# A change to a kernel

A Trainium2 kernel in raw Bass. Each change is traced through the code before it is run; then its result is given, and at the end why.

## The inputs

From the reference program:

~~~python
D_MODEL = 1024
BATCH = 1
SEQ = 1024
DEPTH = 1
DEC_BATCH = 1
DEC_SEQ = 64
PAST_LEN = 128
CHUNK = 64
SB_HEADS = 8
SB_HEAD_DIM = 128
SB_WIDTH = SB_HEADS * SB_HEAD_DIM
Q_BLOCK = 128
HG_HEADS = 8
HG_KEY_DIM = 128
HG_VAL_DIM = 128
HG_KEY_WIDTH = HG_HEADS * HG_KEY_DIM
HG_VAL_WIDTH = HG_HEADS * HG_VAL_DIM
HG_BLOCK = CHUNK // 4
LB_FLOOR = 1e-30
N_EXPERTS = 64
TOP_K = 8
N_GROUPS = 8
TOPK_GROUPS = 4
D_EXPERT = 256
D_SHARED = 256
ROUTE_SCALE = 2.5
EXPERT_BLOCK = 128
NEG_BIG = -1e9
ALPHA = (2 * DEPTH) ** 0.25
BETA = (8 * DEPTH) ** -0.25
LN_EPS = 1e-5
RMS_EPS = 1e-6
IN_SPLITS = (SB_WIDTH, SB_WIDTH, SB_WIDTH, HG_KEY_WIDTH, HG_KEY_WIDTH, HG_VAL_WIDTH, HG_VAL_WIDTH, D_MODEL, D_MODEL)
IN_WIDTH = sum(IN_SPLITS)
kernel_name = "stickbreak_hgrn2_moe_deepnorm_stream"
F32 = jnp.float32
_drawn_inputs = setup_inputs
def setup_inputs(seed: int = 0) -> dict:
    key = jax.random.key(seed)
    ks = jax.random.split(key, 24)
    def nrm(k, shape, scale):
        return jax.random.normal(k, shape, F32) * scale
    col_scale = jnp.asarray(np.concatenate(
        [np.full((s,), BETA if i in (2, 5) else 1.0, np.float32) for i, s in enumerate(IN_SPLITS)]))
    return {
        "x_prompt": nrm(ks[0], (BATCH, SEQ, D_MODEL), 1.0),
        "x_sample": nrm(ks[1], (DEC_BATCH, DEC_SEQ, D_MODEL), 1.0),
        "cache_sb_k": nrm(ks[2], (DEPTH, DEC_BATCH, PAST_LEN, SB_HEADS, SB_HEAD_DIM), 1.0),
        "cache_sb_v": nrm(ks[3], (DEPTH, DEC_BATCH, PAST_LEN, SB_HEADS, SB_HEAD_DIM), BETA),
        "state_hgrn": nrm(ks[4], (DEPTH, DEC_BATCH, HG_HEADS, HG_KEY_DIM, HG_VAL_DIM), 0.5),
        "ln_in_g": 1.0 + nrm(ks[5], (D_MODEL,), 0.02),
        "ln_in_b": nrm(ks[6], (D_MODEL,), 0.02),
        "w_in": nrm(ks[7], (DEPTH, D_MODEL, IN_WIDTH), D_MODEL ** -0.5) * col_scale,
        "w_out": nrm(ks[8], (DEPTH, SB_WIDTH, D_MODEL), SB_WIDTH ** -0.5 * BETA),
        "hg_norm": 1.0 + nrm(ks[9], (DEPTH, HG_VAL_DIM), 0.02),
        "hg_lb_logits": nrm(ks[10], (DEPTH, HG_KEY_WIDTH), 0.1),
        "ln1_g": 1.0 + nrm(ks[11], (DEPTH, D_MODEL), 0.02),
        "ln1_b": nrm(ks[12], (DEPTH, D_MODEL), 0.02),
        "w_router": nrm(ks[13], (DEPTH, D_MODEL, N_EXPERTS), D_MODEL ** -0.5),
        "router_bias": nrm(ks[14], (DEPTH, N_EXPERTS), 0.01),
        "w_exp_gate": nrm(ks[15], (DEPTH, N_EXPERTS, D_MODEL, D_EXPERT), D_MODEL ** -0.5),
        "w_exp_up": nrm(ks[16], (DEPTH, N_EXPERTS, D_MODEL, D_EXPERT), D_MODEL ** -0.5),
        "w_exp_down": nrm(ks[17], (DEPTH, N_EXPERTS, D_EXPERT, D_MODEL), D_EXPERT ** -0.5 * BETA),
        "w_sh_gate": nrm(ks[18], (DEPTH, D_MODEL, D_SHARED), D_MODEL ** -0.5),
        "w_sh_up": nrm(ks[19], (DEPTH, D_MODEL, D_SHARED), D_MODEL ** -0.5),
        "w_sh_down": nrm(ks[20], (DEPTH, D_SHARED, D_MODEL), D_SHARED ** -0.5 * BETA),
        "ln2_g": 1.0 + nrm(ks[21], (DEPTH, D_MODEL), 0.02),
        "ln2_b": nrm(ks[22], (DEPTH, D_MODEL), 0.02),
    }
def setup_inputs(seed=0):
    import zlib
    import numpy as np
    out = dict(_drawn_inputs(seed))
    spreads = {}
    factors = {'cache_sb_k': 3.578, 'state_hgrn': 8.0, 'hg_norm': 3.02, 'ln2_g': 2.749, 'ln2_b': 2.828}
    for name, (base, spread) in spreads.items():
        noise = np.random.default_rng([zlib.crc32(name.encode()), seed]).standard_normal(out[name].shape)
        drawn = base * np.exp(spread * noise) if base else spread * noise
        out[name] = __import__('jax').numpy.asarray(drawn.astype(out[name].dtype))
    for name, factor in factors.items():
        out[name] = (out[name] * factor).astype(out[name].dtype)
    return out
~~~

## The kernel

This version passes the check below. Parts that the changes do not touch are left out, as marked.

~~~python
from contextlib import ExitStack
import concourse.bass as bass
import numpy as np
from concourse import mybir
F32 = mybir.dt.float32
I32 = mybir.dt.int32
U32 = mybir.dt.uint32
F32R = mybir.dt.float32r
ACT = mybir.ActivationFunctionType
ALU = mybir.AluOpType
AX = mybir.AxisListType
P = 128
D = 1024
KT = D // P
SEQ, DEC, PAST = 1024, 64, 128
T = SEQ + DEC
NT = (T + P - 1) // P
HEADS = 8
NE, NGRP, TOPG, TOPK = 64, 8, 4, 8
EPG = NE // NGRP
FE = 256
# ... lines 22 to 28 left out
LN2 = float(np.log(2.0))
CAP = 192
LOW = 64
LATE = 1 << 16
# ... lines 33 to 38 stand in the diff
          if n * (LEAST + 1) <= T * TOPK)
SLOTS = NE * CAP + OVB * P
LEVELS = [1, 2, 4, 8, 16, 32, 64]
NL = len(LEVELS)
CHUNKS = [(0, 368), (368, 368), (736, 352)]
(C_SQ, C_SK, C_SV, C_HQ, C_HF, C_HI, C_HG, C_GS, C_GH) = range(0, 9 * D, D)
def rows(t):
    return P if t < NT - 1 else T - P * (NT - 1)
# ... lines 47 to 55 left out
class Phase:
    def __init__(self, nc, names, software_dma=()):
        self.nc, self.stack = nc, ExitStack()
        self.sems = [self.stack.enter_context(nc.semaphore(n)) for n in names.split()]
        self.queued = [self.sems[names.split().index(n)] for n in software_dma]
    def __enter__(self):
        self.block_ctx = self.nc.Block()
        return self.block_ctx.__enter__(), self.sems
    def __exit__(self, *a):
# ... lines 65 to 69 left out
        numbers = sorted(s.num for s in self.sems)
# ... lines 71 to 92 left out
def build(nc, a, o):
    ctx = ExitStack()
    with ctx:
        def sb(name, shape, dt=F32):
            return ctx.enter_context(nc.sbuf_tensor(name, shape, dt))
# ... lines 98 to 100 left out
        h2_d = dram("h2_d", [T, D])
        mT_d = dram("mT_d", [P, HEADS, T])
        ps = ctx.enter_context(nc.psum_tensor("ps", [P, 8, 512], F32))
        ident = sb("ident", [P, P])
        ones = sb("ones", [P, P])
        st = sb("st", [P, 2, 20])
        before = sb("before", [P, P])
        place, order = sb("place", [P, NE]), sb("order", [P, NE], I32)
        tok_d = dram("tok_d", [SLOTS, 2], U32)
        plan_d = dram("plan_d", [OVB + 1, 1], I32)
        gates_d = dram("gates_d", [T, NE])
        only_d = dram("only_d", [OVB, NE])
        ys_d = dram("ys_d", [T, D])
        dest_d = dram("dest_d", [P, NT, TOPK], U32)
        picks_d = dram("picks_d", [P, NT, TOPK], U32)
        pairs_d = dram("pairs_d", [P, NT * TOPK * 2], U32)
        step_d, limit_d = dram("step_d", [P, NE]), dram("limit_d", [P, NE])
        def first_experts(stack, suffix):
# ... lines 119 to 125 stand in the diff
        mix_ctx = ExitStack()
        def msb(name, shape, dt=F32):
            return mix_ctx.enter_context(nc.sbuf_tensor(name, shape, dt))
        xT = [msb(name, [P, KT, T], F32R) for name in ("xTh", "xTl")]
        woh, wol = (x[:, :, 0:D] for x in xT)
        with ExitStack() as c2:
            trir = c2.enter_context(nc.sbuf_tensor("trir", [P, 2, P], F32R))
            cap = c2.enter_context(nc.sbuf_tensor("cap", [P, P], F32))
            masks = c2.enter_context(nc.sbuf_tensor("masks", [P, NL + 1, P], F32))
            lbc = c2.enter_context(nc.sbuf_tensor("lbc", [P, 4, HEADS], F32))
            small = c2.enter_context(nc.sbuf_tensor("small", [P, 2], F32))
            mixer(nc, a, o, xn_d, st, xT, woh, wol, ps, ident, ones, before, trir, cap, masks, lbc, small, mT_d)
        with Phase(nc, " ".join((SHARED_SEMAPHORES, BRIDGE_SEMAPHORES, EXPERT_SEMAPHORES))) as (block, sems):
            ns, nb = len(SHARED_SEMAPHORES.split()), len(BRIDGE_SEMAPHORES.split())
            bridge(nc, block, sems[:ns], sems[ns:ns + nb], a, ps, ident, ones, before, st, woh, wol, mT_d, xn_d, h2_d, ys_d, tok_d, plan_d,
                   gates_d, only_d, dest_d, picks_d, pairs_d, step_d, limit_d, place, order, early)
# ... lines 142 to 151 stand in the diff
def constants(nc, ident, ones, before):
    with Phase(nc, "set_up") as (block, (set_up,)):
        @block.gpsimd
        def _(pool):
            pool.memset(ident[:, :], 0.0).then_inc(set_up, 1)
# ... lines 157 to 164 left out
class Weights:
    def __init__(self, nc, name):
        self.nc, self.name = nc, name
    def __enter__(self):
        self.stack = ExitStack()
        self.raw = self.stack.enter_context(self.nc.sbuf_tensor(self.name + "_raw", [P, 2, KT, P], F32))
# ... lines 171 to 189 left out
class MixerSteps:
    def __init__(self):
        self.list, self.groups, self.last, self.at = [], [], [], {}
        first = sum(([("hq", 0, i), ("v", 0, i)] for i in range(3)), [])
# ... lines 194 to 216 left out
        for n, (kind, _, _) in enumerate(self.list):
# ... lines 218 to 223 left out
        return sum((self.three(k, h) for k in ("hq", "v", "q", "k", "V", "K")), []) + [("X", h, 0)]
# ... lines 225 to 235 left out
    def wait_evacuated(self, eng, sems, kind, h, n=3):
# ... lines 237 to 242 left out
def mixer(nc, a, o, xn_d, st, xT, woh, wol, ps, ident, ones, before, trir, cap, masks, lbc, small, mT_d):
    S = MixerSteps()
    UN = attention_units()
# ... lines 246 to 253 left out
    with ExitStack() as c:
        def sb(name, shape, dt=F32):
            return c.enter_context(nc.sbuf_tensor(name, shape, dt))
# ... lines 257 to 269 left out
        with ExitStack() as entry_only:
            xr = entry_only.enter_context(nc.sbuf_tensor("xr_m", [P, 4, D], F32))
            g_in, b_in = (entry_only.enter_context(nc.sbuf_tensor(n + "_m", [P, D], F32)) for n in ("g_in", "b_in"))
# ... lines 273 to 276 left out
        with Phase(nc, "arrived0 arrived1 rounded split mm_done act_read dve_read hn_in ck_in cv_in s_in v_out k_out s_out m_out "
# ... lines 278 to 289 left out
            x_in, x_out = (xr0, xr1, xr2, xr3), (xs0, xs1, xs2, xs3)
# ... lines 291 to 332 left out
            def _(sp):
# ... lines 334 to 363 left out
                def x_load(t):
# ... lines 365 to 368 left out
                    src = a["x_prompt"][0, t * P:t * P + m, :] if t < NT - 1 else a["x_sample"][0, :, :]
# ... lines 370 to 424 left out
            def _(pe):
                def fill(span):
                    for n in range(*span):
# ... lines 428 to 450 left out
                        else:
                            if i == 0:
                                S.wait_evacuated(pe, read, {"V": "v", "I": "hi", "K": "k"}[kind], h)
                            src = kT if kind == "K" else rT
# ... lines 455 to 458 left out
                def attention(h):
                    u0 = NU * h
                    def scores(n):
                        bank, j, qa, wd, c0, dg, first, last = UN[n]
# ... lines 463 to 601 left out
            def _(act):
# ... lines 603 to 694 left out
                def hgrn(h):
# ... lines 696 to 712 left out
                    lo, hi = S.hgrn[h][0]
# ... lines 714 to 788 left out
            def _(dve):
# ... lines 790 to 908 left out
                def hgrn(h):
# ... lines 910 to 944 left out
                    def state(cn):
# ... lines 946 to 957 left out
                        src, dst = (cn % 2, (cn + 1) % 2) if cn < NT - 1 else (2, 3)
# ... lines 959 to 962 left out
                    lo, hi = S.hgrn[h][0]
# ... lines 964 to 1003 left out
                def low(t):
                    for b in range(2):
                        dve.wait_ge(x_high, 2 * t + b + 1)
                        dst, src = turned_tile(xT[1], t, b)
# ... lines 1008 to 1051 left out
            def _(pool):
# ... lines 1053 to 1176 left out
                    attention(h)
                    hgrn(h)
SHARED_SEMAPHORES = "kept yo0 yo1 xi0 xi1 stored0 stored1 y_left y_right x_clear tab_s"
BRIDGE_SEMAPHORES = ("r_in par_in m_in0 m_in1 x_in0 x_in1 m_high m_low mm_done sum_done dve_s var_ready root_ready scaled y_ready t_done h_copied "
# ... lines 1181 to 1190 stand in the diff
            return c.enter_context(nc.sbuf_tensor(name, shape, dt))
        mT = sb("mTo", [P, 2, HEADS, P])
        mh, ml = (sb(n, [P, 2, HEADS, P], F32R) for n in ("mTh", "mTl"))
        gcol, bcol = sb("gcol1", [P, D]), sb("bcol1", [P, D])
        y = sb("y1", [P, 2, D])
        xT = sb("h2T", [P, KT, T])
        wr, rb = sb("wr", [P, KT, NE]), sb("rb", [P, NE])
        wg, wu, wd = sb("swg", [P, KT, FE]), sb("swu", [P, KT, FE]), sb("swd", [P, 2, D])
        hT, sl, ys = sb("shT", [P, 2, T]), sb("ssl", [P, 2, 368]), sb("ys", [P, 2, D])
        gates, chosen = sb("gates", [P, NT, NE]), sb("chosen", [P, NT, NE])
        picks = sb("picks", [P, NT, TOPK], U32)
# ... lines 1202 to 1205 left out
        earlier = sb("earlier", [P, NGRP, NGRP])
        rank, top, tot = sb("rank", [P, 3, NGRP]), sb("top", [P, 8]), sb("tot", [P, 2])
        only = sb("only", [P, NE])
        fill = sb("fill", [P, 2 * FILL], U32)
        tokens = sb("tokens", [P, NT], U32)
# ... lines 1211 to 1216 stand in the diff
        hot, prod = sb("hot", [P, TOPK, NE]), sb("prod_", [P, TOPK, NE])
        pf, df = sb("pf", [P, TOPK]), sb("df", [P, TOPK])
        one64 = sb("one64", [P, NE])
        plan, planf = sb("plan", [P, 2], I32), sb("planf", [P, 2])
        tie_col, key_col, place_col = (sb(n, [P, 1]) for n in ("tie_col", "key_col", "place_col"))
        tie, key, more, fewer, room, limit = (hot[:, k, :] for k in range(6))
        OB, TB, RB, POS, G, U = (0, 1), 2, 4, 5, 6, 7
        NUM, BASE, STEP, _ = (num[:, k, :] for k in range(4))
        gu = [(f, ci) for ci in range(3) for f in range(2)]
        down = [(t, b) for t in range(NT) for b in range(2)]
        kept, yo0, yo1, xi0, _, stored0, stored1, y_left, y_right, x_clear, tab_s = both
        (r_in, par_in, m_in0, m_in1, x_in0, x_in1, m_high, m_low, mm_done, sum_done, dve_s, var_ready, root_ready,
         scaled, y_ready, t_done, h_copied, r_done, s_done, chosen_done, routed, pos_done, slot_read, dest_done, sent,
         filled, w_in, g_done, u_done, sl_done, h_done, d_done, pooled, cnt_done, ranked, ordered, planned, early_in,
         tb_in, tb_f, tbT_done) = sems
        x_in, m_in, stored, y_out = (x_in0, x_in1), (m_in0, m_in1), (stored0, stored1), (yo0, yo1)
# ... lines 1233 to 1235 left out
        def _(sp):
# ... lines 1237 to 1241 left out
            def x_load(t):
# ... lines 1243 to 1246 left out
                sp.dma_start(y[:m, t % 2, :], xn_d[t * P:t * P + m, :]).then_inc(x_in[t % 2], 16)
# ... lines 1248 to 1255 left out
            sp.wait_ge(pooled, 4)
# ... lines 1257 to 1292 left out
        def _(pe):
# ... lines 1294 to 1399 left out
            positions(NT - 1)
            counts()
            gate_up(5)
            shared(5)
# ... lines 1404 to 1412 stand in the diff
        def _(dve):
            ch = Chain(dve, dve_s)
            def sums(t):
                m = rows(t)
                stt = st[:m, t % 2, :]
                dve.wait_ge(x_in[t % 2], 16 * (t // 2 + 1))
# ... lines 1419 to 1436 left out
            def route(t):
# ... lines 1438 to 1440 left out
                if t == 0:
                    dve.wait_ge(pooled, 9)
# ... lines 1443 to 1515 left out
            def blocks():
# ... lines 1517 to 1537 left out
                ch(dve.tensor_scalar(STEP, cnt[:, 1, :], float(P), float(NE * CAP), ALU.mult, ALU.add))
# ... lines 1539 to 1541 left out
                ch(dve.tensor_scalar(planf[:, 0:1], planf[:, 0:1], float(NE - 1), None, ALU.min))
                ch(dve.tensor_copy(planf[:, 1:2], cnt[:, 3, NE - 1:NE]))
                ch(dve.tensor_copy(plan[:, :], planf[:, :]))
                dve.tensor_scalar(only[:, :], NUM, planf[:, 0:1], None, ALU.is_equal).then_inc(planned, 1)
            def tables():
# ... lines 1547 to 1556 stand in the diff
            ch(dve.tensor_copy(NUM, numi[:, :]))
            ch(dve.tensor_copy(rowf[:, 0:1], rowi[:, :]))
            ch(dve.tensor_scalar(BASE, NUM, float(CAP), None, ALU.mult))
            ch(dve.memset(one64[:, :], 1.0))
# ... lines 1561 to 1586 left out
        def _(act):
            def evacuate(t):
                m = rows(t)
                act.wait_ge(t_done, t + 1)
                for b in range(2):
                    act.activation(xT[:, 4 * b:4 * b + 4, t * P:t * P + m],
                                   ps[:, TB + b, :].rearrange("p (k n) -> p k n", k=4)[:, :, 0:m], ACT.Copy).then_inc(h_copied, 1)
# ... lines 1594 to 1662 left out
        def _(pool):
# ... lines 1664 to 1672 left out
            def send(t):
# ... lines 1674 to 1677 left out
                for k in range(TOPK):
                    pool.indirect_dma_start(out=tok_d[:, :], out_offset=bass.IndirectOffsetOnAxis(ap=dest[:m, t, k:k + 1], axis=0),
                                            in_=pairs[:m, t, k, :], in_offset=None, bounds_check=last_slot,
                                            oob_is_err=False).then_inc(sent, 16)
            last_slot = pool.to_reg(SLOTS - 1)
            pool.memset(fill[:, :], NOBODY).then_inc(pooled, 1)
            pool.iota(tokens[:, :], pattern=[[P, NT]], base=0, channel_multiplier=1).then_inc(pooled, 1)
            pool.iota(numi[:, :], pattern=[[1, NE]], base=0, channel_multiplier=0).then_inc(pooled, 1)
            pool.iota(rowi[:, :], pattern=[[0, 1]], base=0, channel_multiplier=1).then_inc(pooled, 1)
            pool.wait_ge(m_low, 1)
            low(1)
            for x in (picks[:, NT - 1, :], dest[:, NT - 1, :], pairs[:, NT - 1, :, :]):
                pool.memset(x, 0).then_inc(pooled, 1)
            pool.memset(earlier[:, :, :], 1.0).then_inc(pooled, 1)
# ... lines 1692 to 1697 stand in the diff
                    low(t + 1)
                shift(t)
                if t >= 4:
                    send(t - 4)
# ... lines 1702 to 1705 left out
            last_token = pool.to_reg(T - 1)
            pool.wait_ge(mm_done, 2 * NT)
            pool.memset(exg[:, :, :, :], 0.0).then_inc(x_clear, 1)
            pool.wait_ge(x_clear, 1)
            pool.wait_ge(tab_s, 4)
            for j, m in ((0, P), (1, PLACE_CAP[0] - P)):
# ... lines 1712 to 1718 stand in the diff
    tiles = [1 + (n > 0) for n in second]
# ... lines 1720 to 1725 stand in the diff
        def sb(name, shape, dt=F32):
            return c.enter_context(nc.sbuf_tensor(name, shape, dt))
        wcol = sb("wcol", [P, 2, 2])
        wgh, wgl, wuh, wul = (sb(n, [P, KT, FE], F32R) for n in ("wgh", "wgl", "wuh", "wul"))
        wdh, wdl = (sb(n, [P, 2, D], F32R) for n in ("wdh", "wdl"))
        xhl = sb("xghl", [P, KT, 2 * CAP], F32R)
# ... lines 1732 to 1741 stand in the diff
        high, low = (gh, uh, dh), (gl, ul, dl)
        GATE, UP, DOWN = range(3)
        def source(n, e):
            x = a[n][0, bass.ds(e, 1)]
            return x.rearrange("o p k n -> p (o k) n") if len(a[n].shape) == 5 else x.rearrange("o (k p) n -> p (o k) n", p=P)
        def high_part(act, which, e):
            arrived, raw, hi = ((g_in, wg, wgh), (u_in, wu, wuh), (d_in, wd, wdh))[which]
            if e >= STATIC:
                act.wait_ge(arrived[e % 2], (16 if which == DOWN else 32) * (e // 2))
            if e:
                act.wait_ge(*((d_done, 2 * upto[e]) if which == DOWN else ((g_done, u_done)[which], e)))
            split_high(act, hi[:, :, :], raw[:, e % 2, :, :]).then_inc(high[which], 1)
        def low_part(dve, which, e):
            raw, hi, lo = ((wg, wgh, wgl), (wu, wuh, wul), (wd, wdh, wdl))[which]
            dve.wait_ge(high[which], e + 1)
            split_low(dve, lo[:, :, :], raw[:, e % 2, :, :], hi[:, :, :]).then_inc(low[which], 1)
        def transposed(e):
# ... lines 1759 to 1765 stand in the diff
            b, c2 = e % 2, second[e]
            src = hT[:, 0:2 * PLACE_CAP[e]].rearrange("p (f n) -> p f n", f=2)
            out = [(first[:, b, :, :], src[:, :, 0:P])]
            if c2:
                out.append((h2[:, b, :, at:at + c2], src[:, :, P:]))
            return out
        def row_tiles(e):
            return ((0, P), (1, second[e]))[:tiles[e]]
        @block.sync
        def _(sp):
# ... lines 1776 to 1796 left out
            for t in range(NT):
                m = rows(t)
                sp.dma_start(xr[:m, t, :], h2_d[t * P:t * P + m, :]).then_inc(ahead_in, 16)
            sp.dma_start(gcol[:, :], a["ln2_g"][0].partition_broadcast(P)).then_inc(ahead_in, 16)
            sp.dma_start(bcol[:, :], a["ln2_b"][0].partition_broadcast(P)).then_inc(ahead_in, 16)
# ... lines 1802 to 1808 stand in the diff
                b = e % 2
# ... lines 1810 to 1816 stand in the diff
            def add(e):
                b = e % 2
                pool.wait_ge(y_ready, 2 * upto[e + 1])
                if second[e]:
                    pool.wait_ge(y_merged, 2 * doubles[e + 1])
                if e:
                    pool.wait_ge(stored[1 - b], 16 * of_buffer[1 - b][e])
                for j, m in row_tiles(e):
                    pool.indirect_dma_start(out=ys_d[:, :], out_offset=rows_of(e, j, m), in_=yo[:m, b, j, :], in_offset=None,
                                            compute_op=ALU.add, bounds_check=last_row, oob_is_err=False).then_inc(stored[b], 16)
# ... lines 1827 to 1835 left out
            for b in range(2):
                pool.wait_ge(stored[b], 16 * of_buffer[b][NE])
        @block.tensor
        def _(pe):
            def turn(e):
                b, c2 = e % 2, second[e]
# ... lines 1842 to 1852 stand in the diff
                pe.wait_ge(x_low, upto[e + 1])
                for which, wh, wl, bank, done in ((GATE, wgh, wgl, GB, g_done), (UP, wuh, wul, UB, u_done)):
                    pe.wait_ge(low[which], e + 1)
                    for f in range(2):
# ... lines 1857 to 1860 left out
                        for k in range(KT):
# ... lines 1862 to 1867 left out
            def wait_copied(e, n):
                if e >= 0:
                    pe.wait_ge(y_ready, 2 * upto[e] + min(n + 1, 2 * tiles[e]))
                    if n >= 2 and second[e]:
                        pe.wait_ge(y_merged, 2 * doubles[e] + n - 1)
            def down(e, following):
                b, cap = e % 2, PLACE_CAP[e]
                pe.wait_ge(low[DOWN], e + 1)
                pe.wait_ge(h_done, upto[e + 1])
                for n in range(2 * tiles[e]):
# ... lines 1878 to 1883 left out
                    for f in range(2):
                        high_w, low_w = (x[:, f, q * 512:(q + 1) * 512] for x in (wdh, wdl))
                        if j:
                            both = h2[:, b, f, 0:LOW + m]
# ... lines 1888 to 1899 left out
                if e:
                    down(e - 1, True)
            down(NE - 1, False)
        @block.scalar
# ... lines 1904 to 1910 stand in the diff
                if e >= 2:
                    act.wait_ge(d_done, 2 * upto[e - 1])
                for part, src in hidden_parts(e, hh, 0):
                    split_high(act, part, src).then_inc(h_high, 1)
            def copy_rows(e):
                b = e % 2
                act.activation(wcol[:, b, :], tabw[:, e:e + 1, :].rearrange("p a j -> p (a j)"), ACT.Copy).then_inc(w_ready, 1)
                act.wait_ge(w_ready, e + 1)
                for n in range(2 * tiles[e]):
                    j, q = divmod(n, 2)
                    m = (P, second[e])[j]
                    act.wait_ge(d_done, 2 * upto[e] + n + 1)
                    if n == 0 and e >= 2:
                        act.wait_ge(stored[b], 16 * of_buffer[b][e])
# ... lines 1925 to 1931 stand in the diff
            act.wait_ge(h2_clear, 1)
            high_part(act, GATE, 0)
            x_high_part(0)
            high_part(act, UP, 0)
            for e in range(NE):
                cap = PLACE_CAP[e]
# ... lines 1938 to 1944 left out
                act.activation(up[:, 0:2 * cap].rearrange("p (f n) -> p f n", f=2), ps[:, UB:UB + 2, cap:2 * cap],
                               ACT.Copy).then_inc(u_part, 1)
                act.wait_ge(gu_sum, 2 * e + 1)
                act.activation(sl[:, 0:2 * cap], gate[:, 0:2 * cap], ACT.Silu).then_inc(s_done, 1)
# ... lines 1949 to 1957 left out
        @block.vector
        def _(dve):
            def x_low_part(e):
# ... lines 1961 to 1966 stand in the diff
                    return
                for q in range(2):
                    dve.wait_ge(y_ready, 2 * upto[e] + 3 + q)
                    out = yo[:c2, b, 1, q * 512:(q + 1) * 512]
                    dve.scalar_tensor_tensor(out=out, in0=ps[:c2, DB[2 + q], :], scalar=wcol[:c2, b, 1:2], in1=out, op0=ALU.mult,
                                             op1=ALU.add).then_inc(y_merged, 1)
# ... lines 1973 to 1978 left out
            for e in range(NE):
                cap = PLACE_CAP[e]
                if e >= 2:
# ... lines 1982 to 1987 stand in the diff
                gate_of, up_of = (x[:, 0:2 * cap].rearrange("p (f n) -> p f n", f=2) for x in (gate, up))
                dve.tensor_copy(gate_of, ps[:, GB:GB + 2, cap:2 * cap]).then_inc(gu_part, 1)
                dve.wait_ge(gu_part, e + 1)
                dve.tensor_tensor(gate_of, gate_of, ps[:, GB:GB + 2, 0:cap], ALU.add).then_inc(gu_sum, 1)
                if e + 1 < NE:
                    low_part(dve, GATE, e + 1)
                dve.wait_ge(u_part, e + 1)
                dve.tensor_tensor(up_of, up_of, ps[:, UB:UB + 2, 0:cap], ALU.add).then_inc(gu_sum, 1)
                dve.wait_ge(gu_sum, 2 * e + 2)
                dve.wait_ge(s_done, e + 1)
                if e:
                    dve.wait_ge(h_high, upto[e])
                dve.tensor_tensor(hT[:, 0:2 * cap], sl[:, 0:2 * cap], up[:, 0:2 * cap], ALU.mult).then_inc(h_s, 1)
                if e + 1 < NE:
                    x_low_part(e + 1)
                dve.wait_ge(h_high, upto[e + 1])
                for (lo, src), (hi, _) in zip(hidden_parts(e, hl, LOW), hidden_parts(e, hh, 0)):
                    split_low(dve, lo, src, hi).then_inc(h_done, 1)
# ... lines 2006 to 2011 left out
def late_slots(nc, tok_d, dest_d, picks_d, pairs_d, step_d, limit_d):
    with ExitStack() as c:
        def sb(name, shape, dt=F32):
            return c.enter_context(nc.sbuf_tensor(name, shape, dt))
# ... lines 2016 to 2019 left out
        pf, df, before = (sb(n, [P, NT * TOPK]) for n in ("lpf", "ldf", "lbefore"))
        hot, prod = sb("lhot", [P, TOPK, NE]), sb("lprod", [P, TOPK, NE])
        with Phase(nc, "lin numbered ldve placed lout", ("lout",)) as (block, (lin, numbered, ldve, placed, lout)):
            @block.sync
            def _(sp):
                for dst, src in ((dest[:, :, :], dest_d[:, :, :]), (picks[:, :, :], picks_d[:, :, :]), (step[:, :], step_d[:, :]),
                                 (limit[:, :], limit_d[:, :]),
                                 (pairs[:, :, :, :].rearrange("p t k o -> p (t k o)"), pairs_d[:, :])):
                    sp.dma_start(dst, src).then_inc(lin, 16)
            @block.vector
            def _(dve):
# ... lines 2031 to 2053 left out
            def _(pe):
                pe.wait_ge(placed, 1)
            @block.scalar
            def _(act):
                act.wait_ge(placed, 1)
            @block.gpsimd
            def _(pool):
# ... lines 2061 to 2063 left out
                for t in range(NT):
                    m = rows(t)
                    for k in range(TOPK):
                        pool.indirect_dma_start(out=tok_d[:, :], out_offset=bass.IndirectOffsetOnAxis(ap=dest[:m, t, k:k + 1], axis=0),
                                                in_=pairs[:m, t, k, :], in_offset=None, bounds_check=last_slot,
                                                oob_is_err=False).then_inc(lout, 16)
                pool.wait_ge(lout, 16 * NT * TOPK)
def overflow(nc, a, ps, ident, h2_d, ys_d, tok_d, plan_d, gates_d, only_d, dest_d, picks_d, pairs_d, step_d, limit_d, bufs):
    wg, wu, wd, xg, sl, yo = bufs
    with ExitStack() as c:
        idx = c.enter_context(nc.sbuf_tensor("oidx", [P, 2], U32))
        gr, on, pr = (c.enter_context(nc.sbuf_tensor(n, [P, NE], F32)) for n in ("ogr", "oon", "opr"))
        wt_ = c.enter_context(nc.sbuf_tensor("ow", [P, 1], F32))
        xgT = c.enter_context(nc.sbuf_tensor("oxT", [P, 1, KT, P], F32))
        hT = c.enter_context(nc.sbuf_tensor("ohT", [P, 2, P], F32))
# ... lines 2079 to 2081 left out
        with nc.Fori(0, OVB) as i:
            with nc.If(i < total):
                with Phase(nc, "oin ocl ox ot ocp ogu os oh od osc oy oout", ("ox", "oout")) as (block, (
                        oin, cleared, ox, ot, ocp, ogu, os_, oh, od, osc, oy, oout)):
                    first = NE * CAP + i * P
                    @block.sync
                    def _(sp):
                        sp.dma_start(idx[:, :], tok_d[bass.ds(first, P), :]).then_inc(oin, 16)
                        e = sp.value_load(plan_d[bass.ds(i, 1), 0:1], min_val=0, max_val=NE - 1)
                        for dst, n in ((wg, "w_exp_gate"), (wu, "w_exp_up")):
                            sp.dma_start(dst[:, 0, :, :], a[n][0, bass.ds(e, 1)].rearrange("o p k n -> p (o k) n")).then_inc(oin, 16)
                        sp.dma_start(wd[:, 0, :, :], a["w_exp_down"][0, bass.ds(e, 1), :, :].rearrange("o (k p) n -> p (o k) n", p=P)) \
                            .then_inc(oin, 16)
                        sp.dma_start(on[:, :], only_d[bass.ds(i, 1), :].rearrange("o e -> (o e)").partition_broadcast(P)).then_inc(oin, 16)
                    @block.gpsimd
                    def _(pool):
# ... lines 2098 to 2102 left out
                        pool.indirect_dma_start(out=gr[:, :], out_offset=None, in_=gates_d[:, :], in_offset=at,
                                                bounds_check=T - 1, oob_is_err=False).then_inc(ox, 16)
                        pool.indirect_dma_start(out=yo[:, 0, 0, :], out_offset=None, in_=ys_d[:, :], in_offset=at,
                                                bounds_check=T - 1, oob_is_err=False).then_inc(ox, 16)
                        pool.indirect_dma_start(out=xg[:, 0, 0, :], out_offset=None, in_=h2_d[:, :],
                                                in_offset=at, bounds_check=T - 1, oob_is_err=False).then_inc(ox, 16)
                        pool.wait_ge(oy, 2)
                        pool.indirect_dma_start(out=ys_d[:, :], out_offset=at, in_=yo[:, 0, 0, :], in_offset=None,
                                                bounds_check=T - 1, oob_is_err=False).then_inc(oout, 16)
                        pool.wait_ge(oout, 16)
# ... lines 2113 to 2120 stand in the diff
                            for f in range(2):
                                for k in range(KT):
                                    mm = pe.matmul(ps[:, bank, f * P:(f + 1) * P], wt[:, 0, k, f * P:(f + 1) * P], xgT[:, 0, k, 0:P],
                                                   start=k == 0, stop=k == KT - 1)
# ... lines 2125 to 2131 left out
                    def _(act):
# ... lines 2133 to 2137 left out
                    def _(dve):
# ... lines 2139 to 2152 left out
def combine(nc, o, ys_d, gcol, bcol, xr):
    with ExitStack() as c:
# ... lines 2155 to 2159 left out
        with Phase(nc, "x_in0 x_in1 x_in2 x_in3 x_in4 x_in5 x_in6 x_in7 x_in8 eps_set summed centre spread_ready root_ready inverted "
# ... lines 2161 to 2163 left out
            x_in = (x_in0, x_in1, x_in2, x_in3, x_in4, x_in5, x_in6, x_in7, x_in8)
            @block.sync
            def _(sp):
# ... lines 2167 to 2176 left out
            def _(dve):
# ... lines 2178 to 2201 left out
            def _(act):
                act.wait_ge(eps_set, 1)
                for t in range(NT):
# ... lines 2205 to 2207 left out
                    act.activation(mean[:m, col], total[:m, col], ACT.Copy, scale=-1.0 / D).then_inc(centre, 1)
# ... lines 2209 to 2211 left out
                    act.activation(root[:m, col], spread[:m, col], ACT.Sqrt, scale=1.0 / D, bias=eps[:m, :]).then_inc(root_ready, 1)
# ... lines 2213 to 2215 left out
_OUTS = [(1, SEQ, D), (1, DEC, D), (1, 1, SEQ, HEADS, P), (1, 1, SEQ, HEADS, P), (1, 1, HEADS, P, P),
         (1, 1, DEC, HEADS, P), (1, 1, DEC, HEADS, P), (1, 1, HEADS, P, P)]
def kernel(**inputs):
    import concourse.bacc as bacc
    from concourse.bass_utils import run_bass_kernel_spmd
    nc = bacc.Bacc("TRN2", target_bir_lowering=False, num_devices=1)
    arrays, args = {}, {}
# ... lines 2223 to 2229 stand in the diff
    outs = [nc.dram_tensor(f"out_{i}", s, F32, kind="ExternalOutput").ap() for i, s in enumerate(_OUTS)]
    build(nc, args, outs)
    r = run_bass_kernel_spmd(nc, [arrays], core_ids=[0])
    return tuple(r.results[0][f"out_{i}"] for i in range(len(_OUTS)))
~~~

## The check

Each version is built for the chip and then run in the instruction-level simulator with its race detector on. The run must end, and the outputs must be finite and agree with the reference within bounds. A version can fail by a data race, a semaphore race, a deadlock, NaN or inf, wrong values, a read of memory that it has not written, or a refusal by the build. The simulator fills memory that was never written with NaN and refuses most reads of bytes that still belong to an earlier tile.

## Change 1, to the kernel above

~~~diff
--- before.py
+++ after.py
@@ -33,6 +33,7 @@
 NOBODY = 4 * T
 STATIC = 2
 RANK_CAPS = [(4, 192), (10, 176), (28, 160), (40, 152), (50, 144), (NE, 128)]
+QUAD = 32
 PLACE_CAP = [next(cap for end, cap in RANK_CAPS if r < end) for r in range(NE)]
 LEAST = min(PLACE_CAP)
 OVB = max(min(n * -(-(T - LEAST) // P), (T * TOPK - n * (LEAST + 1)) // P + n) for n in range(1, NE + 1)
@@ -119,7 +120,7 @@
             return [stack.enter_context(nc.sbuf_tensor(n + suffix, shape, dt)) for n, shape, dt in (
                 ("wg", [P, 2, KT, FE], F32), ("wu", [P, 2, KT, FE], F32), ("wd", [P, 2, 2, D], F32), ("xg", [P, 2, 2, D], F32),
                 ("tab", [P, NE, 2], U32), ("tabw", [P, NE, 2], F32), ("tb", [NE, CAP, 2], U32), ("tbf", [NE, CAP], F32),
-                ("twice", [NE, 2, LOW], F32))]
+                ("twice", [NE, 2, LOW], F32), ("tabq", [P, NE], U32))]
         constants(nc, ident, ones, before)
         with ExitStack() as c2:
             early = first_experts(c2, "_early")
@@ -142,10 +143,10 @@
             mix_ctx.close()
             c2 = ctx.enter_context(ExitStack())
             first_experts(c2, "_reserved")
-            wg, wu, wd, xg, tab, tabw = early[:6]
+            wg, wu, wd, xg, tab, tabw, tabq = early[:6] + early[-1:]
             bufs = [wg, wu, wd, xg] + [c2.enter_context(nc.sbuf_tensor(n, shape, F32)) for n, shape in (
                 ("sl", [P, 2 * CAP]), ("yo", [P, 2, 2, D]))]
-            ahead = experts(nc, block, sems[:ns], sems[ns + nb:], a, ps, ident, h2_d, ys_d, order, tab, tabw, bufs)
+            ahead = experts(nc, block, sems[:ns], sems[ns + nb:], a, ps, ident, h2_d, ys_d, order, tab, tabw, tabq, bufs)
         overflow(nc, a, ps, ident, h2_d, ys_d, tok_d, plan_d, gates_d, only_d, dest_d, picks_d, pairs_d, step_d, limit_d, bufs)
         c2.close()
         combine(nc, o, ys_d, *ahead)
@@ -1181,10 +1182,10 @@
                      "r_done s_done chosen_done routed pos_done slot_read dest_done sent filled w_in g_done u_done sl_done h_done d_done pooled "
                      "cnt_done ranked ordered planned early_in tb_in tb_f tbT_done")
 EXPERT_SEMAPHORES = ("x_gu_part x_gu_sum x_g_in0 x_g_in1 x_u_in0 x_u_in1 x_d_in0 x_d_in1 x_t_done x_x_high x_x_low x_gh x_gl x_uh x_ul x_dh x_dl "
-                     "x_g_done x_u_done x_s_done x_h_s x_h_high x_h_done x_d_done x_y_ready x_w_ready x_st0 x_st1 x_h2_clear x_u_part x_y_merged x_ahead_in")
+                     "x_g_done x_u_done x_s_done x_h_s x_h_high x_h_done x_d_done x_y_ready x_w_ready x_st0 x_st1 x_h2_clear x_u_part x_y_merged x_ahead_in x_q_done")
 def bridge(nc, block, both, sems, a, ps, ident, ones, before, st, woh, wol, mT_d, xn_d, h2_d, ys_d, tok_d, plan_d, gates_d, only_d, dest_d,
            picks_d, pairs_d, step_d, limit_d, place, order, early):
-    ewg, ewu, ewd, exg, tab, tabw, tb, tbf, twice = early
+    ewg, ewu, ewd, exg, tab, tabw, tb, tbf, twice, tabq = early
     FILL = SLOTS // P
     with ExitStack() as c:
         def sb(name, shape, dt=F32):
@@ -1211,6 +1212,7 @@
         pairs = sb("pairs", [P, NT, TOPK, 2], U32)
         dest = sb("dest", [P, NT, TOPK], U32)
         num = sb("num", [P, 4, NE])
+        quad, quarter = sb("quad", [NE, 4, QUAD]), sb("quarter", [P, 1])
         numi, rowi, rowf = sb("numi", [P, NE], I32), sb("rowi", [P, 1], I32), sb("rowf", [P, 1])
         cnt, slot = sb("cnt", [P, 4, NE]), sb("slot", [P, NE])
         acc = sb("acc", [P, 2, NE])
@@ -1404,9 +1406,10 @@
             order_out()
             for t in range(6, NT):
                 shared(t)
-            pe.wait_ge(tb_f, 2)
+            pe.wait_ge(tb_f, 3)
             pe.wait_ge(planned, 1)
-            for n, lhs in enumerate((tbf[:, 0:P], tb[:, 0:P, 1].bitcast(F32), tbf[:, P:], twice[:, :, :].rearrange("e o s -> e (o s)"))):
+            for n, lhs in enumerate((tbf[:, 0:P], tb[:, 0:P, 1].bitcast(F32), tbf[:, P:], twice[:, :, :].rearrange("e o s -> e (o s)"),
+                                     quad[:, :, :].rearrange("e q s -> e (q s)"))):
                 mm = pe.matmul(ps[:lhs.shape[-1], RB, n * NE:(n + 1) * NE], lhs, place[:NE, :], start=True, stop=True)
             mm.then_inc(tbT_done, 1)
         @block.vector
@@ -1547,10 +1550,13 @@
                 dve.wait_ge(tb_in, 16)
                 dve.tensor_copy(twice[:, :, :], tb[:, P:P + LOW, 1].bitcast(F32).unsqueeze(1).to_broadcast([NE, 2, LOW])).then_inc(tb_f, 1)
                 dve.tensor_copy(tbf[:, :], tb[:, :, 0]).then_inc(tb_f, 1)
+                dve.tensor_copy(quad[:, :, :], tb[:, P:P + QUAD, 0].unsqueeze(1).to_broadcast([NE, 4, QUAD])).then_inc(tb_f, 1)
                 dve.wait_ge(tbT_done, 1)
                 for j, m in ((0, P), (1, CAP - P)):
                     dve.tensor_copy(tab[:m, :, j], ps[:m, RB, 2 * j * NE:(2 * j + 1) * NE]).then_inc(tab_s, 1)
                     dve.tensor_copy(tabw[:, :, j], ps[:, RB, (2 * j + 1) * NE:(2 * j + 2) * NE]).then_inc(tab_s, 1)
+                dve.wait_ge(pooled, 13)
+                dve.tensor_scalar(tabq[:, :], ps[:, RB, 4 * NE:5 * NE], 4.0, quarter[:, 0:1], ALU.mult, ALU.add).then_inc(tab_s, 1)
             dve.wait_ge(m_high, 1)
             split_low(dve, ml[:, 0, :, :], mT[:, 0, :, :], mh[:, 0, :, :]).then_inc(m_low, 1)
             dve.wait_ge(pooled, 4)
@@ -1692,6 +1698,9 @@
             pool.wait_ge(pooled, 8)
             pool.affine_select(out=earlier[:, :, :], in_=earlier[:, :, :], compare_op=ALU.is_ge, fill=0.0, base=-1,
                                pattern=[[1, NGRP], [-1, NGRP]], channel_multiplier=0).then_inc(pooled, 1)
+            pool.wait_ge(pooled, 9)
+            for q in range(4):
+                pool.memset(quarter[QUAD * q:QUAD * (q + 1), :], float(q)).then_inc(pooled, 1)
             pool.wait_ge(par_in, 32)
             for t in range(NT):
                 if t >= 1 and t + 1 < NT:
@@ -1712,7 +1721,7 @@
                 pool.indirect_dma_start(out=exg[:m, 0, j, :], out_offset=None, in_=h2_d[:, :],
                                         in_offset=bass.IndirectOffsetOnAxis(ap=tab[:m, 0, j:j + 1], axis=0),
                                         bounds_check=last_token, oob_is_err=False).then_inc(xi0, 16)
-def experts(nc, block, both, sems, a, ps, ident, h2_d, ys_d, order, tab, tabw, bufs):
+def experts(nc, block, both, sems, a, ps, ident, h2_d, ys_d, order, tab, tabw, tabq, bufs):
     wg, wu, wd, xg, sl, yo = bufs
     C2 = max(PLACE_CAP) - P
     second = [cap - P for cap in PLACE_CAP]
@@ -1720,6 +1729,8 @@
     upto = [sum(tiles[:e]) for e in range(NE + 1)]
     of_buffer = [[sum(tiles[r] for r in range(b, e, 2)) for e in range(NE + 1)] for b in range(2)]
     doubles = [upto[e] - e for e in range(NE + 1)]
+    quartered = [0 < n <= QUAD for n in second]
+    quarters = [sum(quartered[:e]) for e in range(NE + 1)]
     GB, UB, TB, DB = 0, 2, 5, (4, 1, 2, 3)
     LIST = 4
     with ExitStack() as c:
@@ -1732,10 +1743,11 @@
         gate, up = sb("gate", [P, 2 * CAP]), sb("up", [P, 2 * CAP])
         hT = sb("hT", [P, 2 * CAP])
         hh, hl, h2 = (sb(n, [P, 2, 2, P], F32R) for n in ("hTh", "hTl", "hT2"))
+        x2 = sb("x2T", [P, KT, QUAD])
         gcol, bcol, xr = sb("gcol2", [P, D]), sb("bcol2", [P, D]), sb("xr2", [P, NT, D])
         (gu_part, gu_sum, gi0, gi1, ui0, ui1, di0, di1, t_done, x_high, x_low, gh, gl, uh, ul, dh, dl,
                 g_done, u_done, s_done, h_s, h_high, h_done, d_done, y_ready, w_ready, st0, st1, h2_clear,
-                u_part, y_merged, ahead_in) = sems
+                u_part, y_merged, ahead_in, q_done) = sems
         kept, yo0, yo1, xi0, xi1, h2_stored0, h2_stored1, y_left, y_right, x_clear, tab_s = both
         y_out, x_in = (yo0, yo1), (xi0, xi1)
         g_in, u_in, d_in, stored = (gi0, gi1), (ui0, ui1), (di0, di1), (st0, st1)
@@ -1759,7 +1771,7 @@
             cap, c2 = PLACE_CAP[e], second[e]
             out = [(xhl[:, :, 0:P], xhl[:, :, cap:cap + P], ps[:, TB:TB + 2, :].rearrange("p b (k n) -> p (b k) n", n=P))]
             if c2:
-                out.append((xhl[:, :, P:cap], xhl[:, :, cap + P:2 * cap],
+                out.append((xhl[:, :, P:cap], xhl[:, :, cap + P:2 * cap], x2[:, :, 0:c2] if quartered[e] else
                             ps[:, TB + 2, 0:KT * c2].rearrange("p (k n) -> p k n", n=c2)))
             return out
         def hidden_parts(e, first, at):
@@ -1802,7 +1814,7 @@
             sp.wait_ge(ahead_in, 16 * (NT + 2))
         @block.gpsimd
         def _(pool):
-            last_row = pool.to_reg(T - 1)
+            last_row, last_quarter = pool.to_reg(T - 1), pool.to_reg(4 * T - 1)
             def rows_of(e, j, m):
                 return bass.IndirectOffsetOnAxis(ap=tab[:m, e, j:j + 1], axis=0)
             def gather(e):
@@ -1810,7 +1822,17 @@
                 if e >= 2:
                     pool.wait_ge(x_in[b], 16 * of_buffer[b][e])
                     pool.wait_ge(t_done, e - 1)
+                    if quartered[e - 2]:
+                        pool.wait_ge(q_done, quarters[e - 1])
+                if quartered[e] and not quarters[e]:
+                    pool.wait_ge(tab_s, 5)
                 for j, m in row_tiles(e):
+                    if j and quartered[e]:
+                        pool.indirect_dma_start(out=xg[:, b, 1, 0:D // 4], out_offset=None,
+                                                in_=h2_d[:, :].rearrange("t (q n) -> (t q) n", q=4),
+                                                in_offset=bass.IndirectOffsetOnAxis(ap=tabq[:, e:e + 1], axis=0),
+                                                bounds_check=last_quarter, oob_is_err=False).then_inc(x_in[b], 16)
+                        continue
                     pool.indirect_dma_start(out=xg[:m, b, j, :], out_offset=None, in_=h2_d[:, :],
                                             in_offset=rows_of(e, j, m), bounds_check=last_row,
                                             oob_is_err=False).then_inc(x_in[b], 16)
@@ -1842,11 +1864,12 @@
                 pe.wait_ge(x_in[b], 16 * of_buffer[b][e + 1])
                 if e:
                     pe.wait_ge(x_low, upto[e])
+                first, rest = (xg[:m, b, j, :].rearrange("r (p k) -> r k p", k=KT) for j, m in ((0, P), (1, c2 or 1)))
                 for k in range(KT):
-                    mm = pe.transpose(ps[:, TB + k // 4, k % 4 * P:(k % 4 + 1) * P], xg[:, b, 0, k * P:(k + 1) * P], ident[:, :])
-                if c2:
+                    mm = pe.transpose(ps[:, TB + k // 4, k % 4 * P:(k % 4 + 1) * P], first[:, k, :], ident[:, :])
+                if c2 and not quartered[e]:
                     for k in range(KT):
-                        mm = pe.transpose(ps[:, TB + 2, k * c2:(k + 1) * c2], xg[:c2, b, 1, k * P:(k + 1) * P], ident[:c2, :c2])
+                        mm = pe.transpose(ps[:, TB + 2, k * c2:(k + 1) * c2], rest[:, k, :], ident[:c2, :c2])
                 mm.then_inc(t_done, 1)
             def gate_up(e):
                 cap = PLACE_CAP[e]
@@ -1904,7 +1927,9 @@
         def _(act):
             def x_high_part(e):
                 act.wait_ge(t_done, e + 1)
-                for hi, _, src in transposed(e):
+                for n, (hi, _, src) in enumerate(transposed(e)):
+                    if n and quartered[e]:
+                        act.wait_ge(q_done, quarters[e + 1])
                     split_high(act, hi, src).then_inc(x_high, 1)
             def hidden_high(e):
                 act.wait_ge(h_s, e + 1)
@@ -1925,7 +1950,7 @@
                     part = slice(LOW, LOW + m) if j else slice(0, P)
                     act.activation(yo[:m, b, j, q * 512:(q + 1) * 512], ps[part, DB[n], :], ACT.Copy,
                                    scale=wcol[part, b, j:j + 1]).then_inc(y_ready, 1)
-            act.wait_ge(tab_s, 4)
+            act.wait_ge(tab_s, 5)
             act.wait_ge(x_clear, 1)
             act.wait_ge(h2_stored0, 16 * 5)
             act.wait_ge(h2_stored1, 16 * 4)
@@ -1961,6 +1986,14 @@
                 for n, (hi, lo, src) in enumerate(transposed(e)):
                     dve.wait_ge(x_high, upto[e] + n + 1)
                     split_low(dve, lo, src, hi).then_inc(x_low, 1)
+            def quarters_turned(e):
+                if not quartered[e]:
+                    return
+                b = e % 2
+                dve.wait_ge(x_in[b], 16 * of_buffer[b][e + 1])
+                dve.wait_ge(x_high, upto[e])
+                dve.wait_ge(x_low, upto[e])
+                dve.transpose(x2[:, :, :], xg[:, b, 1, 0:D // 4].rearrange("p (c k) -> p k c", k=KT)).then_inc(q_done, 1)
             def merge(e):
                 b, c2 = e % 2, second[e]
                 if not c2:
@@ -1982,6 +2015,8 @@
                     merge(e - 2)
                 if e:
                     low_part(dve, DOWN, e - 1)
+                if e + 1 < NE:
+                    quarters_turned(e + 1)
                 dve.wait_ge(g_done, e + 1)
                 if e:
                     dve.wait_ge(s_done, e)
@@ -2113,8 +2148,9 @@
                     @block.tensor
                     def _(pe):
                         pe.wait_ge(ox, 48)
+                        turned = xg[:, 0, 0, :].rearrange("r (p k) -> r k p", k=KT)
                         for k in range(KT):
-                            mm = pe.transpose(ps[:, k // 4, k % 4 * P:(k % 4 + 1) * P], xg[:, 0, 0, k * P:(k + 1) * P], ident[:, :])
+                            mm = pe.transpose(ps[:, k // 4, k % 4 * P:(k % 4 + 1) * P], turned[:, k, :], ident[:, :])
                         mm.then_inc(ot, 1)
                         pe.wait_ge(ocp, 1)
                         for wt, bank in ((wg, 2), (wu, 3)):
@@ -2223,7 +2259,7 @@
     for name in _INS:
         x = np.asarray(inputs[name])
         if name in ("w_exp_gate", "w_exp_up"):
-            x = x.reshape(1, NE, KT, P, FE).transpose(0, 1, 3, 2, 4)
+            x = x.reshape(1, NE, P, KT, FE)
         x = np.ascontiguousarray(x)
         arrays[f"in_{name}"] = x
         args[name] = nc.dram_tensor(f"in_{name}", x.shape, mybir.dt.from_np(x.dtype), kind="ExternalInput").ap()
~~~

### Trace

1. Hunks in order.
- `QUAD = 32`.
- `first_experts` gains `tabq` [P, NE] U32, passed to `bridge` and `experts`.
- New semaphore `x_q_done`.
- Bridge tiles `quad` [NE,4,32] and `quarter` [P,1].
- PE waits `tb_f` 3; a fifth matmul goes to `ps[:, RB, 256:320]`.
- DVE `tables` writes `quad`, waits `pooled` 13, writes `tabq`, adds a fifth `tab_s` increment.
- Pool waits `pooled` 9, then issues four memsets of `quarter`.
- `quartered`, `quarters`, and tile `x2` [P,8,32].
- `transposed` takes `x2` as second source.
- `gather` gains waits on `q_done` and `tab_s` 5, and a quarter-row gather into `xg[:, b, 1, 0:256]`.
- `turn` and `overflow` transpose strided views `r (p k) -> r k p`.
- ACT waits `q_done` and `tab_s` 5.
- DVE `quarters_turned(e + 1)` transposes into `x2`.
- Host layout of gate and up weights becomes `reshape(1, NE, P, KT, FE)`.

2. Counts. `second` is 64 for e 0–3, 48 for 4–9, 32 for 10–27, 24 for 28–39, 16 for 40–49, 0 for 50–63. So `quartered` holds for e 10–49, and `quarters[e+1] = e-9` there. `tiles` is 2 up to e=49, so `upto[e] = 2e`. The quartered branch still issues one DMA with +16 on `x_in[b]`, so `of_buffer` is unchanged.

3. `pooled`. The printed increments are fill, tokens, numi, rowi (4), three memsets (7), `earlier` memset (8), `affine_select` (9), then four `quarter` memsets (13). DVE's `wait_ge(pooled, 13)` needs all of them. Could the existing `dve.wait_ge(pooled, 9)` in `route` be met by a `quarter` memset instead of `affine_select`? The new `pool.wait_ge(pooled, 9)` holds the memsets until 9 has been reached, so no. The memsets start at partitions 0, 32, 64, 96. Pool lines 1664–1672 are left out; the unchanged constants 4, 8 and 9 agree with the printed count.

4. `tb_f` and the fifth matmul. Three DVE copies increment, and PE waits for 3, which covers `quad`. `quad` flattens to [64,128], and the output is partitions 0–127, columns 256–319 of bank RB = 4, inside 512. It has `start=True, stop=True`. The Trainium skill, PSUM — Partial Sum Buffer, states that a first matmul clears written-bits and leaves data, so the four earlier results stay readable. `tbT_done` sits on the last matmul and DVE reads after `wait_ge(tbT_done, 1)`. The source `tb` is U32 converted to fp32, with values at most 4352, exact.

5. `tabq` values. Partition p = 32q + s holds token(slot 128+s)·4 + q. The view `(t q) n` has rows of 256, and row 4t+q is features 256q..256q+255 of token t. The bound is 4·1088−1 = 4351; an empty slot gives 4·4352+q = 17408+q, out of bounds and skipped under `oob_is_err=False`. Operands: PSUM tensor input, an immediate, an SBUF pointer scalar, U32 output in SBUF, all legal for DVE.

6. `tab_s`. Bridge Pool keeps `wait_ge(tab_s, 4)` for `tab[:m, 0, j]`. Can the fifth increment count among the first four? All five come from DVE, whose queue is strict FIFO, and the `tabq` instruction is issued last, so 4 is still the `tab`/`tabw` copies. The first reader of `tabq` is gather(10), where `quartered[10] and not quarters[10]` gives `wait_ge(tab_s, 5)`. Bank 4 is also `DB[0]` in `experts`. ACT now waits `tab_s` 5 before `high_part(act, GATE, 0)`, and the down matmuls follow from ACT's later work, so the new PSUM read ends before bank 4 is rewritten.

7. Layout. The weight at (p, k) is now feature 8p+k. `first[:, k, :]` picks columns 8p+k, so its transpose puts feature 8p+k on partition p: a match. `rest` and the overflow `turned` use the same view. With c2 = 0 `rest` is a one-row view that is never used. In the DVE transpose, input partition 32q+s, element (k, c) is feature 256q+8c+k of slot s. The Trainium skill, VectorE: DVE Perf Modes, gives 32×32 block transposes, so the output partition 32q+c, element (k, s) holds feature 8(32q+c)+k, matching the weights. `x2[:, :, 0:c2]` selects slots 128..128+c2−1. The early weight loads in the bridge are in left-out lines. The skill does not say whether a strided input to this transpose is refused.

8. Unwritten bytes in `xg[:, b, 1, 0:256]`. The transpose reads all 128 partitions. `pool.memset(exg[:, :, :, :], 0.0)` wrote the whole tile, so skipped rows hold zeros or finite earlier data. `x2` is written in full by `quarters_turned(10)` before ACT's `wait_ge(q_done, 1)`.

9. Ordering on `xg`. `quarters_turned(e)` waits `x_in[b] >= 16·of_buffer[b][e+1]`; for e=10 that is experts 0,2,..,10, 12 DMAs, 192. Could gather(12) add to `x_in[0]` before that wait passes? gather(12) waits `q_done >= quarters[11] = 1`, raised by this transpose, which closes both the semaphore question and the overwrite of the rows. Middle: gather(30) waits `quarters[29] = 19`, the transpose of e=28. Last: gather(51) waits `quarters[50] = 40`, e=49. gather(10) overwrites rows that PE read for e=8, closed by `t_done >= 9`.

10. Ordering on `x2`, a single buffer. Readers for e−1 are ACT's second `split_high` and DVE's second `split_low`. `wait_ge(x_high, upto[e])` and `wait_ge(x_low, upto[e])` cover both: e=11 needs 22, all parts of experts 0–10. DVE reads `x2` in `x_low_part` after `x_high >= upto[e]+2`, which follows ACT's `q_done` wait.

11. ACT's write of `xhl` in `x_high_part(e)`: the `t_done >= e+1` wait remains ahead of both parts, and `t_done` still rides on the last PE transpose of `turn(e)`. Bank TB+2 is unused for quartered experts, which removes accesses and no waits.

12. Cycle? In DVE trip e, `quarters_turned(e+1)` comes before `wait_ge(g_done, e+1)`. It needs `x_low >= upto[e+1]`, raised by `x_low_part(e)` in trip e−1 (already done), and gather(e+1). gather(e+1) needs `t_done >= e` (turn(e−1), long done) and `q_done` from DVE trip e−2. The remaining question is what Pool issues before gather(e+1). `add(r)` needs `y_merged` from `merge(r)`, run in DVE trip r+2 ahead of the new call, so any add up to e−2 can finish. An `add(e−1)` ahead of gather(e+1) would need DVE trip e+1, while `x_low_part(e+1)` in trip e already needs gather(e+1) through `turn`; that order cannot exist in running code. `add(e−2)` needs `down(e−2)`, whose DVE inputs come from trip e−1 or earlier. The Pool loop (1827–1835) is left out. No cycle appears in printed lines.

13. Space. Growth per partition: `tabq` 256 B, `quad` 512 B, `quarter` 4 B, `x2` 1024 B. The total cannot be formed from the printed lines. `_early` and `_reserved` grow alike, and `tabq` is within the reserved list.

14. Weighing. No race, miscount or layout error follows from the printed lines. The riskiest new access is the DVE transpose reading `xg[:, b, 1, 0:256]` against gather(e+2), closed by `pool.wait_ge(q_done, quarters[e - 1])`. Residual risks are a build refusal of the strided transpose or for space, then the unseen Pool order. The forecast is a pass.

Verdict before the run: it passes the check (chance of passing: 66 in 100).

### Result

The version failed with a data race.

~~~text
RaceCondition: Serialization hazard (Pool instruction with Q7 core 0 writing SBUF partitions 32-47 then Pool instruction with Q7 core 2 writing SBUF partitions 32-47): the earlier instruction is Pool instruction #1000 and engine Pool is only synchronized with Pool instructions through #998 when the current instruction issues; two Q7 cores both reading, or both writing, the same 16 SBUF partitions at the same time can corrupt data and hang the Pool engine (seen on trn2 hardware). Make the Pool engine wait for the earlier instruction's completion before it issues the current one.
Earlier instruction:
I-18924 :  PL Memset out=[dt.float32@quarter_set+32:[[1, 32], [1, 1]]] mode=Const constant=1065353216  update:S[pooled]++1
Current instruction:
I-18929 :  PL TensorTensor wait:S[scaled]>=1 out=[dt.float32@y1_set:[[2048, 128], [1, 1024]]] in=[dt.float32@y1_set:[[2048, 128], [1, 1024]], dt.float32@bcol1_set:[[1024, 128], [1, 1024]]] op=AluOpType.add  update:S[y_ready]++1
~~~

## Trying a fix

The message pairs two Pool instructions. The earlier, I-18924 and Pool #1000, is the memset of `quarter` from partition 32; its constant 1065353216 is the bit pattern of 1.0, so q = 1. The current one, I-18929, adds `bcol1` to `y1` over 128 partitions and waits only for `scaled`. Cores count from an operand's start partition, so the memset's core 0 and the addition's core 2 both write partitions 32-47. Pool is synchronized through #998 only: the added loop raises `pooled` to 13, yet Pool itself waits for no more than 9. The memsets for q = 2 and 3 are exposed likewise. A repair has to make Pool wait for all four before any later compute. One wait after the loop covers every follower; among themselves the memsets write disjoint partitions.

~~~diff
--- before.py
+++ after.py
@@ -1702,4 +1702,5 @@
             for q in range(4):
                 pool.memset(quarter[QUAD * q:QUAD * (q + 1), :], float(q)).then_inc(pooled, 1)
+            pool.wait_ge(pooled, 13)
             pool.wait_ge(par_in, 32)
             for t in range(NT):
~~~

The count reaches 13 only when all four memsets have completed, so every later Pool instruction is ordered after them. The wait depends on nothing but earlier Pool work, so it adds no cycle; it takes no space. The count agrees with the wait that DVE already makes. The remaining risk is a second fault that the early stop hid, in the quarter-row gathers, the block transpose or its `q_done` order; the counts recounted there agree. Chance of passing: 80 in 100.

The patched version passed the check.

The run confirms that the one wait removes the race and that the rest of the change agrees with the reference; the patched version was not run on a chip. The patch cures the fault: Pool holds its next work until all four memsets of `quarter` have completed. Only the overlap of those memsets with Pool's following instructions is given up; every hunk of the change stays. The try's "A repair has to make Pool wait for all four before any later compute" asks more than the fault needs: the memset for q = 0 starts at partition 0, so a later instruction that also starts there serves its partitions with the same cores.

## Why change 1 failed

The rule is that two Q7 cores must not both read, or both write, the same 16 partitions at once, even in different tensors; it comes from the message, which reports corruption and hangs on trn2. The Trainium skill, GPSIMD Engine Reference, states that consecutive Pool instructions are no barrier between cores. Before the change, the printed Pool writes ahead of the `for t in range(NT)` loop start at partition 0, so in those lines each partition group stayed with one core.

The trace in hindsight. Step 3 reached the lines and left them: "The memsets start at partitions 0, 32, 64, 96." It counted `pooled` to 13 correctly and checked what precedes the memsets and DVE's `wait_ge(pooled, 13)`. It did not ask which cores run a memset that starts at partition 32, and no step looked at the next Pool instruction.

The printed code showed the gap: after the memset loop comes `pool.wait_ge(par_in, 32)`, and on the first trip `low(t + 1)` is skipped and `shift(t)` follows, with no printed Pool wait on `pooled` at 13. The body of `shift` is left out.

Step 14's "No race, miscount or layout error follows from the printed lines" is false as to the race, and it named the wrong riskiest access. The refusal of the strided transpose or for space that it held possible did not come: the patched version was built and passed. The counts in steps 2, 5, 9 and 10 hold.

To carry over. When a change adds a Pool compute instruction, compare the start partitions of its operands with those of the Pool instructions before and after it. Where the starts put two different cores on the same 16 partitions, both reading or both writing, in any tensor, check that Pool waits in between for the first one's completion, directly or through another engine that waited for it. A wait by another engine alone does not hold Pool.
